# A change to a kernel

A Trainium2 kernel in Tile for eight cores. Each change is traced through the code before it is run; then its result is given, and at the end why.

## The inputs

From the reference program:

~~~python
D_MODEL = 1024
BATCH = 1
SEQ = 512
DEPTH = 2
D_MIX = D_MODEL
CONV_DIM = D_MIX // 2
CONV_GROUPS = 8
CONV_WIDTH = 31
GLA_HEADS = 4
GLA_VAL_DIM = D_MIX // 2
GLA_HEAD_V = GLA_VAL_DIM // GLA_HEADS
GLA_KEY_DIM = GLA_VAL_DIM // 2
GLA_HEAD_K = GLA_KEY_DIM // GLA_HEADS
GATE_RANK = 16
GATE_TAU = 16.0
GLA_CHUNK = 64
IN_COLS = 2 * CONV_DIM + 2 * GLA_KEY_DIM + 2 * GLA_VAL_DIM + GATE_RANK
MEM_LEN = 256
X_HEADS = 4
X_HEAD_DIM = D_MODEL // X_HEADS
D_FF = int(math.ceil(8 * D_MODEL / 3 / 256) * 256)
DEEPNORM_ALPHA = (2 * DEPTH) ** 0.25
DEEPNORM_BETA = (8 * DEPTH) ** -0.25
LN_EPS = 1e-5
kernel_name = "hybrid_conv_gla_deepnorm_trunk"
_drawn_inputs = setup_float32
def setup_float32(seed: int = 0) -> dict:
    key = jax.random.key(0)
    ks = jax.random.split(key, 24)
    nrm = lambda k, shape, scale: jax.random.normal(k, shape, jnp.float32) * scale
    gain = lambda k, shape: 1.0 + nrm(k, shape, 0.02)
    L = DEPTH
    return {
        "x": nrm(ks[0], (BATCH, SEQ, D_MODEL), 1.0),
        "mem": nrm(ks[1], (BATCH, MEM_LEN, D_MODEL), 1.0),
        "ln0_g": gain(ks[2], (D_MODEL,)),
        "ln0_b": nrm(ks[3], (D_MODEL,), 0.02),
        "w_in": nrm(ks[4], (L, D_MODEL, IN_COLS), D_MODEL ** -0.5),
        "w_a2": nrm(ks[5], (L, GATE_RANK, GLA_KEY_DIM), GATE_RANK ** -0.5),
        "b_a": nrm(ks[6], (L, GLA_KEY_DIM), 0.01),
        "conv_w": nrm(ks[7], (L, CONV_WIDTH, CONV_DIM), CONV_WIDTH ** -0.5),
        "conv_b": nrm(ks[8], (L, CONV_DIM), 0.02),
        "conv_ln_g": gain(ks[9], (L, CONV_DIM)),
        "conv_ln_b": nrm(ks[10], (L, CONV_DIM), 0.02),
        "gla_norm_g": gain(ks[11], (L, GLA_HEAD_V)),
        "w_mix_out": nrm(ks[12], (L, D_MIX, D_MODEL), DEEPNORM_BETA * D_MIX ** -0.5),
        "ln1_g": gain(ks[13], (L, D_MODEL)),
        "ln1_b": nrm(ks[14], (L, D_MODEL), 0.02),
        "w_xq": nrm(ks[15], (L, D_MODEL, D_MODEL), D_MODEL ** -0.5),
        "w_xkv": jnp.concatenate([
            nrm(ks[16], (L, D_MODEL, D_MODEL), D_MODEL ** -0.5),
            nrm(jax.random.fold_in(ks[16], 1), (L, D_MODEL, D_MODEL), DEEPNORM_BETA * D_MODEL ** -0.5)], axis=-1),
        "w_xo": nrm(ks[17], (L, D_MODEL, D_MODEL), DEEPNORM_BETA * D_MODEL ** -0.5),
        "ln2_g": gain(ks[18], (L, D_MODEL)),
        "ln2_b": nrm(ks[19], (L, D_MODEL), 0.02),
        "w_ffn_in": nrm(ks[20], (L, D_MODEL, 2 * D_FF), D_MODEL ** -0.5),
        "w_ffn_out": nrm(ks[21], (L, D_FF, D_MODEL), DEEPNORM_BETA * D_FF ** -0.5),
        "ln3_g": gain(ks[22], (L, D_MODEL)),
        "ln3_b": nrm(ks[23], (L, D_MODEL), 0.02),
    }
def setup_float32(seed=0):
    import zlib
    import numpy as np
    out = dict(_drawn_inputs(seed))
    spreads = {}
    factors = {'b_a': 8.0, 'conv_b': 6.678, 'conv_ln_g': 24.45, 'conv_ln_b': 24.628, 'gla_norm_g': 21.96}
    for name, (base, spread) in spreads.items():
        noise = np.random.default_rng([zlib.crc32(name.encode()), seed]).standard_normal(out[name].shape)
        drawn = base * np.exp(spread * noise) if base else spread * noise
        out[name] = __import__('jax').numpy.asarray(drawn.astype(out[name].dtype))
    for name, factor in factors.items():
        out[name] = (out[name] * factor).astype(out[name].dtype)
    return out
def setup_inputs():
    return {k: jnp.asarray(v).astype(jnp.bfloat16) for k, v in setup_float32(0).items()}
~~~

## The kernel

This version passes the check below. Parts that the changes do not touch are left out, as marked.

~~~python
import numpy as np
import concourse.bass as bass
import concourse.tile as tile
from concourse import mybir
BF = mybir.dt.bfloat16
F32 = mybir.dt.float32
AF = mybir.ActivationFunctionType
OP = mybir.AluOpType
AX = mybir.AxisListType
G8 = [list(range(8))]
D = 1024
T = 64
KT = 8
L = 2
ALPHA = float((2 * L) ** 0.25)
EPS = 1e-5
TAPS = 31
# ... lines 18 to 24 stand in the diff
    eight = ("core_a", "core_b", "hbm")
# ... lines 26 to 31 stand in the diff
    V, S, P, GP = nc.vector, nc.scalar, nc.tensor, nc.gpsimd
    out = outs[0]
    pid = nc.partition_id()
    lt = np.zeros((8, 128, 8), np.float32)
    for c in range(8):
        lt[c, :, :c] = 1.0
    lt_table = nc.inline_tensor(lt, "lt_table")
    def after(inst, dep, sync):
        cls = mybir.DependencyClass.Sync if sync else mybir.DependencyClass.NoSync
        tc.add_manual_dep(inst.ins, dep.ins.name, mybir.DependencyInfo(cls, mybir.DependencyReason.DATA),
                          reason="order")
    with (
        tc.sbuf_pool(name="wts", bufs=1) as wp,
        tc.sbuf_pool(name="cst", bufs=1) as cp,
        tc.sbuf_pool(name="act", bufs=1) as ap,
        tc.sbuf_pool(name="tmp", bufs=1) as tp,
        tc.psum_pool(name="ps", bufs=8) as pp,
    ):
        def ps(dtype=F32):
            n = 512 if dtype == F32 else 1024
            return pp.tile([128, n], dtype, tag="ps", name="ps")
# ... lines 53 to 58 left out
        def act(*a, **kw):
            i = S.activation(*a, **kw)
            after(i, last["tab"], False)
            last["fn"].append(i)
            return i
        table(LNEXP)
        chain = []
        def load(dst, src):
            i = nc.sync.dma_start(dst, src)
            if len(chain) >= DEPTH:
                after(i, chain[-DEPTH], True)
            chain.append(i)
# ... lines 71 to 75 left out
        for nm, n in (("ln0_g", 8), ("ln0_b", 8), ("b_a", 4)):
            s_ = ins[nm][:] if nm.startswith("ln0") else ins[nm][:, :].flatten()
# ... lines 78 to 84 left out
        rowsB = cp.tile([122, 128], BF, name="rowsB")
        ltm = cp.tile([128, 8], F32, name="ltm")
        def load_rows():
            r0 = 0
            for nm, n in (("conv_b", 8), ("conv_ln_g", 8), ("conv_ln_b", 8), ("gla_norm_g", 2), ("ln1_g", 16),
                          ("ln1_b", 16), ("ln2_g", 16), ("ln2_b", 16), ("ln3_g", 16), ("ln3_b", 16)):
                GP.dma_start(rowsB[r0:r0 + n, :], ins[nm][:, :].flatten().rearrange("(a b) -> a b", b=128))
                voff[nm] = 20 + r0
                r0 += n
            GP.dma_start(ltm[:], lt_table[bass.ds(pid, 1), :, :].rearrange("o p j -> (o p) j"))
        W = {}
        def load_w_in(l):
            t = wp.tile([128, KT, 2576], BF, tag="w_in", name="w_in")
            src = ins["w_in"][l].rearrange("(k p) c -> p k c", p=128)
            for i, (a, b) in enumerate(((512, 1024), (0, 512), (2048, 2576), (1024, 1536), (1536, 2048))):
                for k in (0, 4):
                    load(t[:, k:k + 4, a:b], src[:, k:k + 4, a:b])
            W["in", l] = t
        def load_sq(l, nm, key):
            t = wp.tile([128, KT, D], BF, tag=key, name=key)
            src = ins[nm][l].rearrange("(k p) c -> p k c", p=128)
# ... lines 106 to 117 stand in the diff
            for k in range(0, KT, 4):
                for gu in range(2):
                    load(t[:, gu, k:k + 4, :], src[:, k:k + 4, bass.ds(pid * FS + gu * FF, FS)])
            t2 = wp.tile([128, 3, D], BF, tag="wfo", name="wfo")
            load(t2[:, 0:2, :], ins["w_ffn_out"][l][0:256, :].rearrange("(k p) c -> p k c", p=128))
            load(t2[0:96, 2, :], ins["w_ffn_out"][l][256:352, :])
# ... lines 124 to 136 stand in the diff
        GP.affine_select(ident[:], ident[:], [[-1, 128]], OP.is_equal, 0.0, base=0, channel_multiplier=1)
        ones_d = cp.tile([128, 128], BF, name="ones_d")
        V.memset(ones_d[:], 1.0 / 1024)
        ident2 = cp.tile([128, 64], BF, name="ident2")
        V.memset(ident2[:], 1.0)
        for r in (slice(0, 64), slice(64, 128)):
            GP.affine_select(ident2[r], ident2[r], [[-1, 64]], OP.is_equal, 0.0, base=0, channel_multiplier=1)
        ones_c = cp.tile([128, 128], BF, name="ones_c")
        V.memset(ones_c[:], 1.0 / 512)
        ones_v = cp.tile([128, 128], BF, name="ones_v")
        V.memset(ones_v[:], 1.0 / 128)
        tri = cp.tile([128, 64], F32, name="tri")
        V.memset(tri[:], 1.0)
        for r in (slice(0, 64), slice(64, 128)):
            GP.affine_select(tri[r], tri[r], [[1, 64]], OP.is_ge, 0.0, base=0, channel_multiplier=-1)
        rst = cp.tile([128, 2, 64], F32, name="rst")
        V.memset(rst[:], 1.0)
        V.memset(rst[:, :, 0:1], 0.0)
# ... lines 155 to 160 stand in the diff
        cwt = cp.tile([128, 4, 62], BF, name="cwt")
        def pvec(nm, l, n):
            o = voff[nm] + l * n
            return prm[:, o:o + n]
        def halves(K):
            return [(0, K // 2), (K // 2, K)]
        def layer_norm(y, y2, K, ones, g, b, dst):
            st, st2 = ps(), ps()
            for k in range(K):
                P.matmul(st[:, 0:T], ones[:], y[:, k, :], start=(k == 0), stop=(k == K - 1))
            for k in range(K):
                P.matmul(st2[:, 0:T], ones[:], y2[:, k, :], start=(k == 0), stop=(k == K - 1))
            m2 = tp.tile([128, T], F32, tag="m2", name="m2")
            S.activation(m2[:], st[:, 0:T], AF.Square)
            d = tp.tile([128, K, T], F32, tag="lnd", name="d")
            V.tensor_tensor(d[:], y, st[:, 0:T].unsqueeze(1).broadcast_to([128, K, T]), OP.subtract)
            var = tp.tile([128, T], F32, tag="var", name="var")
            V.tensor_tensor(var[:], st2[:, 0:T], m2[:], OP.subtract)
            lv = tp.tile([128, T], F32, tag="lv", name="lv")
            act(lv[:], var[:], AF.Ln, bias=epsb[:])
            rs = tp.tile([128, T], F32, tag="rs", name="rs")
            act(rs[:], lv[:], AF.Exp, scale=-0.5)
            V.tensor_tensor(d[:], d[:], g.unsqueeze(2).broadcast_to([128, K, T]), OP.mult)
            z = tp.tile([128, K, T], BF, tag="lnz", name="z")
            for a, e in halves(K):
# ... lines 186 to 192 stand in the diff
                s = slice(4 * i, 4 * i + 4)
# ... lines 194 to 199 stand in the diff
            for hi, ks in enumerate(kh):
                for b in range(2):
                    for c in range(4):
                        for k in ks:
                            cc = b * 4 + c
                            P.matmul(o[b][:, c * T:(c + 1) * T], w[:, k, cc * 128:(cc + 1) * 128], x[:, k, :],
# ... lines 206 to 235 stand in the diff
            act(e[:], e[:], AF.Exp, scale=-1.0)
            act(e[:], e[:], AF.Ln, bias=1.0)
            s = tp.tile([128, 256], F32, tag="ss" + name, name="ss")
            act(s[:], e[:], AF.Exp, scale=-1.0)
            return s
        def mixer(l, h, dg, mid):
            w = W["in", l]
            c4 = lambda a: a.rearrange("p (c t) -> p c t", c=4)
            r3 = lambda a: a.rearrange("p (a t) -> p a t", a=2)
            def cols(o, c0):
                for c in range(4):
                    for k in range(KT):
                        P.matmul(o[:, c * T:(c + 1) * T], w[:, k, c0 + c * 128:c0 + (c + 1) * 128], h[:, k, :],
                                 start=(k == 0), stop=(k == KT - 1))
            bcg, bca, b3 = ps(), ps(), ps()
            cols(bcg, 512)
            cols(bca, 0)
            sc = sigmoid(bcg[:, 0:256], "c")
            ue = tp.tile([128, 4, HALO + T], BF, tag="ue", name="ue")
            pay1 = tp.tile([128, 4, HALO], BF, tag="pay1", name="pay1")
            V.tensor_tensor(pay1[:], c4(sc[:])[:, :, T - HALO:], c4(bca[:, 0:256])[:, :, T - HALO:], OP.mult)
            ga = ap.tile([128, 9, 4 * HALO], BF, tag="ga", name="ga")
            V.memset(ga[:, 0, :], 0.0)
            with tc.collective(replica_groups=G8, shared_outs=[ga[:, 1:9, :]], sems=1) as cc:
                (recv,) = cc.sems
                cc.remote_dma_broadcast_einops(ga[:, 1:9, :], pay1[:].rearrange("p c t -> p (c t)"), remote_sem=recv,
                                               repeat="R p f -> S p R f")
                cc.wait_inc(recv, 16, acquire=[ga[:, 1:9, :]])
            V.tensor_tensor(ue[:, :, HALO:], c4(sc[:]), c4(bca[:, 0:256]), OP.mult)
            br, bqk, bv = ps(), ps(), ps()
# ... lines 266 to 279 left out
            V.tensor_tensor(zs[:], r3(zp[:, 0:128]), pvec("b_a", l, 2).unsqueeze(2).broadcast_to([128, 2, T]), OP.add)
            za = tp.tile([128, 2, T], F32, tag="za", name="za")
            S.activation(za[:], zs[:], AF.Abs)
            act(za[:], za[:], AF.Exp, scale=-1.0)
            act(za[:], za[:], AF.Ln, bias=1.0)
            gg = tp.tile([128, 2, T], F32, tag="gg", name="gg")
            V.scalar_tensor_tensor(gg[:], zs[:], 0.0, za[:], OP.min, OP.subtract)
            bc = tp.tile([128, 2, T], F32, tag="bc", name="bc")
            V.tensor_tensor_scan(bc[:].rearrange("p a t -> p (a t)"), rst[:].rearrange("p a t -> p (a t)"),
                                 gg[:].rearrange("p a t -> p (a t)"), 0.0, OP.mult, OP.add)
            pay2 = tp.tile([128, 130], F32, tag="pay2", name="pay2")
            bl = pay2[:, 128:130]
            V.tensor_scalar(bl, bc[:, :, T - 1], 1.0 / 16, None, OP.mult)
            ee = tp.tile([128, 3, 2, T], F32, tag="ee", name="ee")
            for t in range(2):
                act(ee[:, 2, t, :], bc[:, t, :], AF.Exp, scale=-1.0 / 16, bias=bl[:, t:t + 1])
            act(ee[:, 0], bc[:], AF.Exp, scale=1.0 / 16)
            act(ee[:, 1], bc[:], AF.Exp, scale=-1.0 / 16)
            qe = tp.tile([128, 2, T], BF, tag="qe", name="qe")
# ... lines 299 to 304 stand in the diff
            for par in range(2):
                r = slice(par * 64, par * 64 + 64)
                for t in range(2):
# ... lines 308 to 313 stand in the diff
                for t in range(2):
                    P.matmul(up[r, t * 128:(t + 1) * 128], kt[r, t * 64:(t + 1) * 64], vv[r, t * 128:(t + 1) * 128],
                             start=True, stop=True)
            V.tensor_copy(pay2[:, 0:128].bitcast(BF), up[:, 0:256])
            gs = ap.tile([128, 8, 130], F32, tag="rcv", name="gs")
            with tc.collective(replica_groups=G8, shared_outs=[gs[:]], sems=1) as cc:
                (recv,) = cc.sems
                cc.remote_dma_broadcast_einops(gs[:], pay2[:], remote_sem=recv, repeat="R p f -> S p R f")
# ... lines 322 to 335 stand in the diff
                r = slice(par * 64, par * 64 + 64)
# ... lines 337 to 355 stand in the diff
            V.tensor_tensor(bm[:], blg, lt2, OP.mult)
            pr = tp.tile([128, 2, 8], F32, tag="pr", name="pr")
            V.tensor_tensor_scan(pr[:].rearrange("p a j -> p (a j)"), rst8[:].rearrange("p a j -> p (a j)"),
                                 bm[:].rearrange("p a j -> p (a j)"), 0.0, OP.mult, OP.add)
            V.tensor_tensor(bm[:], pr[:, :, 7:8].broadcast_to([128, 2, 8]), pr[:], OP.subtract)
            act(bm[:], bm[:], AF.Exp)
            V.tensor_tensor(bm[:], bm[:], lt2, OP.mult)
            qw = tp.tile([128, 2, 8, T], BF, tag="qw", name="qw")
            for t in range(2):
                V.tensor_tensor(qw[:, t], qe[:, t, :].unsqueeze(1).broadcast_to([128, 8, T]),
                                bm[:, t, :].unsqueeze(2).broadcast_to([128, 8, T]), OP.mult)
# ... lines 367 to 384 stand in the diff
            act(rsr[:], lvr[:], AF.Exp, scale=-0.5)
            og = tp.tile([128, 256], F32, tag="og", name="og")
# ... lines 387 to 418 stand in the diff
                tq = ps()
# ... lines 420 to 441 stand in the diff
            hf = ap.tile([128, 8, 512], BF, tag="hf", name="hf")
            with tc.collective(replica_groups=G8, shared_outs=[hf[:]], sems=1) as cc:
                (recv,) = cc.sems
# ... lines 445 to 450 stand in the diff
            hid = tp.tile([128, 3, 512], BF, tag="hid", name="hid")
            for i, (c0, n) in enumerate(HT):
                gp, upp = ps(), ps()
                for gu, o in ((0, gp), (1, upp)):
                    for k in range(KT):
                        P.matmul(o[0:n, :], wi[:, gu, k, c0:c0 + n], hv[:, :, k, :], start=(k == 0), stop=(k == KT - 1))
                sg = tp.tile([128, 512], BF, tag="sg", name="sg")
                act(sg[0:n, :], gp[0:n, :], AF.Silu)
                V.tensor_tensor(hid[0:n, i, :], sg[0:n, :], upp[0:n, :], OP.mult)
            table(LNEXP)
            snd = ap.tile([128, 8, 8, T], BF, tag="hf", name="snd")
            for c in range(8):
                o = ps()
                for i, (c0, n) in enumerate(HT):
                    P.matmul(o[:], wo[0:n, i, c * 128:(c + 1) * 128], hid[0:n, i, :], start=(i == 0), stop=(i == 2))
                if c % 2 == 0:
                    V.tensor_copy(snd[:, :, c, :], o[:].rearrange("p (s t) -> p s t", s=8))
                else:
                    S.activation(snd[:, :, c, :], o[:].rearrange("p (s t) -> p s t", s=8), AF.Copy)
            rcv = ap.tile([128, 8, 512], BF, tag="rcv", name="rcv")
            with tc.collective(replica_groups=G8, shared_outs=[rcv[:]], sems=1) as cc:
                (recv,) = cc.sems
# ... lines 473 to 479 stand in the diff
                    P.matmul(acc[b][:, 0:256], ident[:], rcv[:, r, b * 256:(b + 1) * 256], start=(r == 0), stop=(r == 7))
            h3 = ap.tile([128, KT, T], BF, tag="h", name="h")
            residual_norm([acc[0][:, 0:256], acc[1][:, 0:256]], h2, "ln3", l, h3)
            return h3
        xt = [ps(BF), ps(BF)]
        y0 = tp.tile([128, KT, T], BF, tag="y", name="y0")
        y02 = tp.tile([128, KT, T], BF, tag="lny2", name="y02")
        for b in range(2):
            for k in range(4):
                P.transpose(xt[b][:, k * T:(k + 1) * T], xrow[:, (4 * b + k) * 128:(4 * b + k + 1) * 128], ident[0:64, 0:64])
            sl = slice(4 * b, 4 * b + 4)
            V.tensor_copy(y0[:, sl].rearrange("p k t -> p (k t)"), xt[b][:, 0:256])
            S.activation(y02[:, sl].rearrange("p k t -> p (k t)"), xt[b][:, 0:256], AF.Square)
        pvA = ps(BF)
        P.transpose(pvA[:, 0:20], rowsA[:], ident[0:20, 0:20])
        V.tensor_copy(prm[:, 0:20], pvA[:, 0:20])
        h = ap.tile([128, KT, T], BF, tag="h", name="h")
        layer_norm(y0[:], y02[:], KT, ones_d, pvec("ln0_g", 0, 8), pvec("ln0_b", 0, 8), h[:])
        pvB = ps(BF)
# ... lines 499 to 501 left out
        def build_diag(l):
            dg = wp.tile([128, 4, TAPS, 64], BF, tag="dg", name="dg")
            for c in range(4):
                if l == 0 and c < 3:
                    for a, e in ((0, 16), (16, 31)):
                        n = e - a
                        V.tensor_tensor(dg[:, c, a:e, :], ident2[:].unsqueeze(1).broadcast_to([128, n, 64]),
                                        cwt[:, c, l * TAPS + a:l * TAPS + e].unsqueeze(2).broadcast_to([128, n, 64]),
                                        OP.mult)
                    continue
                for w0 in range(0, TAPS, 8):
                    n = min(8, TAPS - w0)
                    for hf_ in range(2):
                        r = slice(hf_ * 64, hf_ * 64 + 64)
                        src = cwt[r, c, l * TAPS + w0:l * TAPS + w0 + n].unsqueeze(2).broadcast_to([64, n, 64])
                        GP.affine_select(dg[r, c, w0:w0 + n, :], src, [[0, n], [-1, 64]], OP.is_equal, 0.0,
                                         base=0, channel_multiplier=1)
            return dg
        dg = build_diag(0)
# ... lines 521 to 543 stand in the diff
        fp = ps(BF)
# ... lines 545 to 551 stand in the diff
            (recv,) = cc.sems
            cc.remote_dma_broadcast_einops(ff[:], fo[:], remote_sem=recv, repeat="R p f -> S p R f")
            cc.wait_inc(recv, 16, acquire=[ff[:]])
        for hf_ in range(2):
            q = nc.sync if hf_ == 0 else nc.scalar
            q.dma_start(out[0].rearrange("(r p) d -> p r d", r=8)[:, :, hf_ * 512:(hf_ + 1) * 512],
                        ff[hf_ * 64:hf_ * 64 + 64])
~~~

## The check

Each version is built for the chip and then run in the instruction-level simulator with its race detector on. The run must end, and the outputs must be finite and agree with the reference within bounds. A version can fail by a data race, a semaphore race, a deadlock, NaN or inf, wrong values, a read of memory that it has not written, or a refusal by the build. The simulator fills memory that was never written with NaN and refuses most reads of bytes that still belong to an earlier tile. Tile gives a tile its slot at its first write; tiles of one tag take their slots in the order in which the code first writes them, while other ready work may be reordered; a deadlock over slots is found when the kernel is built.

## Change 1, to the kernel above

~~~diff
--- before.py
+++ after.py
@@ -18,7 +18,7 @@
 HALO = 30
 FF = 2816
 FS = FF // 8
-DEPTH = 3
+DEPTH = 2
 LNEXP = "natural_log_exp_and_others"
 SILU = "silu_and_others"
 def input_shard_spec():
@@ -26,6 +26,9 @@
     return {
         "x": (None, eight, None),
         "w_ffn_out": (None, eight, None),
+        "w_xq": (None, None, ("core_a", "core_b")),
+        "w_xo": (None, ("core_a", "core_b"), None),
+        "mem": (None, "hbm", None),
     }
 def kernel(tc, ins, outs):
     nc = tc.nc
@@ -106,12 +109,16 @@
             for k in range(0, KT, 2):
                 load(t[:, k:k + 2, :], src[:, k:k + 2, :])
             W[key, l] = t
-        def load_kv(l):
-            t = wp.tile([128, KT, 256], BF, tag="wkv", name="wkv")
+        def load_att(l):
+            hd = (pid // 2) * 256
+            t = wp.tile([128, 3, KT, 256], BF, tag="wkvq", name="wkvq")
             src = ins["w_xkv"][l].rearrange("(k p) c -> p k c", p=128)
-            load(t[:, :, 0:128], src[:, :, bass.ds(pid * 128, 128)])
-            load(t[:, :, 128:256], src[:, :, bass.ds(pid * 128 + 1024, 128)])
-            W["kv", l] = t
+            load(t[:, 0], src[:, :, bass.ds(hd, 256)])
+            load(t[:, 1], src[:, :, bass.ds(hd + 1024, 256)])
+            load(t[:, 2], ins["w_xq"][l].rearrange("(k p) c -> p k c", p=128))
+            t2 = wp.tile([128, 2, D], BF, tag="wo", name="wo")
+            load(t2[:], ins["w_xo"][l].rearrange("(d p) c -> p d c", p=128))
+            W["kvq", l], W["wo", l] = t, t2
         def load_ffn(l):
             t = wp.tile([128, 2, KT, FS], BF, tag="wfi", name="wfi")
             src = ins["w_ffn_in"][l].rearrange("(k p) c -> p k c", p=128)
@@ -124,13 +131,10 @@
             W["fi", l], W["fo", l] = t, t2
         load_rows()
         load_w_in(0)
-        memr = ap.tile([128, 2, D], BF, tag="hf", name="memr")
-        mem = [memr[:, i, :] for i in range(2)]
-        load(memr[:], ins["mem"][0].rearrange("(i p) d -> p i d", p=128))
-        load_kv(0)
+        memr = ap.tile([128, D], BF, tag="hf", name="memr")
+        load(memr[:], ins["mem"][0])
+        load_att(0)
         load_sq(0, "w_mix_out", "mx")
-        load_sq(0, "w_xq", "xq")
-        load_sq(0, "w_xo", "xo")
         load_ffn(0)
         ident = cp.tile([128, 128], BF, name="ident")
         V.memset(ident[:], 1.0)
@@ -155,6 +159,8 @@
         rst8 = cp.tile([128, 2, 8], F32, name="rst8")
         V.memset(rst8[:], 1.0)
         V.memset(rst8[:, :, 0:1], 0.0)
+        one1 = cp.tile([1, 1], F32, name="one1")
+        V.memset(one1[:], 1.0)
         epsb = cp.tile([128, 1], F32, name="epsb")
         V.memset(epsb[:], EPS)
         prm = cp.tile([128, 142], F32, name="prm")
@@ -186,7 +192,7 @@
                 n = e - a
                 V.tensor_tensor(z[:, a:e], d[:, a:e], rs[:].unsqueeze(1).broadcast_to([128, n, T]), OP.mult)
                 V.tensor_tensor(dst[:, a:e], z[:, a:e], b[:, a:e].unsqueeze(2).broadcast_to([128, n, T]), OP.add)
-        def residual_norm(mm, h, nm, l, dst):
+        def residual_sum(mm, h):
             y = tp.tile([128, KT, T], BF, tag="y", name="y")
             y2 = tp.tile([128, KT, T], BF, tag="lny2", name="y2")
             for i, o in enumerate(mm):
@@ -194,6 +200,9 @@
                 V.scalar_tensor_tensor(y[:, s].rearrange("p k t -> p (k t)"), h[:, s].rearrange("p k t -> p (k t)"),
                                        ALPHA, o, OP.mult, OP.add)
                 S.activation(y2[:, s].rearrange("p k t -> p (k t)"), y[:, s].rearrange("p k t -> p (k t)"), AF.Square)
+            return y, y2
+        def residual_norm(mm, h, nm, l, dst):
+            y, y2 = residual_sum(mm, h)
             layer_norm(y[:], y2[:], KT, ones_d, pvec(nm + "_g", l, 8), pvec(nm + "_b", l, 8), dst[:])
         def proj_T(w, x, kh=((0, 1, 2, 3), (4, 5, 6, 7))):
             o = [ps(), ps()]
@@ -206,30 +215,80 @@
                                      start=(hi == 0 and c == 0 and k == ks[0]),
                                      stop=(hi == 1 and c == 3 and k == ks[-1]))
             return [o[0][:, 0:256], o[1][:, 0:256]]
-        memT = ap.tile([128, KT, 256], BF, name="memT")
-        def make_kv(l):
-            w = W["kv", l]
+        memT = ap.tile([128, KT, 128], BF, name="memT")
+        def make_ab(l):
+            w, wo = W["kvq", l], W["wo", l]
             if l == 0:
-                for i in range(2):
-                    mt = ps(BF)
+                mt = ps(BF)
+                for k in range(KT):
+                    P.transpose(mt[:, k * 128:(k + 1) * 128], memr[:, k * 128:(k + 1) * 128], ident[:])
+                V.tensor_copy(memT[:], mt[:].rearrange("p (k m) -> p k m", k=KT))
+            o = ps()
+            for s_ in range(2):
+                for dt in range(2):
+                    j = 2 * s_ + dt
                     for k in range(KT):
-                        P.transpose(mt[:, k * 128:(k + 1) * 128], mem[i][:, k * 128:(k + 1) * 128], ident[:])
-                    V.tensor_copy(memT[:, :, i * 128:(i + 1) * 128], mt[:].rearrange("p (k m) -> p k m", k=KT))
-            o = ps()
+                        P.matmul(o[:, j * 128:(j + 1) * 128], w[:, s_, k, dt * 128:(dt + 1) * 128], memT[:, k, :],
+                                 start=(k == 0), stop=(k == KT - 1))
+            kvt = tp.tile([128, 4, 128], BF, tag="kvt", name="kvt")
+            S.activation(kvt[:].rearrange("p j m -> p (j m)"), o[:], AF.Copy)
+            wqT = tp.tile([128, 2, D], BF, tag="wqT", name="wqT")
+            for dt in range(2):
+                tq = ps(BF)
+                for k in range(KT):
+                    P.transpose(tq[:, k * 128:(k + 1) * 128], w[:, 2, k, dt * 128:(dt + 1) * 128], ident[:])
+                if dt == 0:
+                    V.tensor_copy(wqT[:, dt], tq[:])
+                else:
+                    S.activation(wqT[:, dt], tq[:], AF.Copy)
+            bb = tp.tile([128, KT], BF, tag="bb", name="bb")
+            V.tensor_copy(bb[:], pvec("ln1_b", l, 8))
+            g16 = tp.tile([128, KT], F32, tag="g16", name="g16")
+            V.tensor_scalar(g16[:], pvec("ln1_g", l, 8), 1.0 / 16, None, OP.mult)
+            pb = ps()
+            for dt in range(2):
+                for k in range(KT):
+                    P.matmul(pb[:, dt:dt + 1], w[:, 2, k, dt * 128:(dt + 1) * 128], bb[:, k:k + 1],
+                             start=(k == 0), stop=(k == KT - 1))
+            bq = tp.tile([128, 2], BF, tag="bq", name="bq")
+            V.tensor_scalar(bq[:], pb[:, 0:2], 1.0 / 16, None, OP.mult)
+            ag = tp.tile([128, KT, 128], BF, tag="ag", name="ag")
+            for b in range(2):
+                ao = ps()
+                for k in range(4):
+                    for dt in range(2):
+                        kk = 4 * b + k
+                        P.matmul(ao[:, k * 128:(k + 1) * 128], wqT[:, dt, kk * 128:(kk + 1) * 128], kvt[:, dt, :],
+                                 start=(dt == 0), stop=(dt == 1))
+                V.tensor_tensor(ag[:, 4 * b:4 * b + 4], ao[:].rearrange("p (k m) -> p k m", k=4),
+                                g16[:, 4 * b:4 * b + 4].unsqueeze(2).broadcast_to([128, 4, 128]), OP.mult)
+            am = ps()
             for k in range(KT):
-                P.matmul(o[:, 0:256], w[:, k, 0:128], memT[:, k, :], start=(k == 0), stop=(k == KT - 1))
-            for i in range(2):
-                for k in range(KT):
-                    P.matmul(o[:, 256 + i * 128:384 + i * 128], memT[:, k, i * 128:(i + 1) * 128],
-                             w[:, k, 128:256], start=(k == 0), stop=(k == KT - 1))
-            mine = ap.tile([128, 512], BF, tag="kvm", name="kvm")
-            S.activation(mine[:], o[:], AF.Copy)
-            full = ap.tile([128, 8, 512], BF, tag="kv", name="kv")
-            with tc.collective(replica_groups=G8, shared_outs=[full[:]], sems=1) as cc:
+                P.matmul(am[:, 0:128], ones_d[:], ag[:, k, :], start=(k == 0), stop=(k == KT - 1))
+            for dt in range(2):
+                P.matmul(pb[0:1, 128:256], bq[:, dt:dt + 1], kvt[:, dt, :], start=(dt == 0), stop=(dt == 1))
+            payA = ap.tile([128, 9, 128], BF, tag="payA", name="payA")
+            V.memset(payA[:, 8, :], 0.0)
+            S.activation(payA[0:1, 8, :], pb[0:1, 128:256], AF.Copy)
+            V.tensor_tensor(payA[:, 0:8], ag[:], am[:, 0:128].unsqueeze(1).broadcast_to([128, KT, 128]), OP.subtract)
+            A = ap.tile([128, 8, 9 * 128], BF, tag="A", name="A")
+            with tc.collective(replica_groups=G8, shared_outs=[A[:]], sems=1) as cc:
                 (recv,) = cc.sems
-                cc.remote_dma_broadcast_einops(full[:], mine[:], remote_sem=recv, repeat="R p f -> S p R f")
-                cc.wait_inc(recv, 16, acquire=[full[:]])
-            return full
+                cc.remote_dma_broadcast_einops(A[:], payA[:].rearrange("p k m -> p (k m)"), remote_sem=recv,
+                                               repeat="R p f -> S p R f")
+                cc.wait_inc(recv, 16, acquire=[A[:]])
+            payB = ap.tile([128, D], BF, tag="payB", name="payB")
+            for b in range(2):
+                bo = ps()
+                for dt in range(2):
+                    P.matmul(bo[:], kvt[:, 2 + dt, :], wo[:, dt, b * 512:(b + 1) * 512], start=(dt == 0), stop=(dt == 1))
+                S.activation(payB[:, b * 512:(b + 1) * 512], bo[:], AF.Copy)
+            B = ap.tile([128, 8, D], BF, tag="B", name="B")
+            with tc.collective(replica_groups=G8, shared_outs=[B[:]], sems=1) as cc:
+                (recv,) = cc.sems
+                cc.remote_dma_broadcast_einops(B[:], payB[:], remote_sem=recv, repeat="R p f -> S p R f")
+                cc.wait_inc(recv, 16, acquire=[B[:]])
+            return A, B
         def sigmoid(src, name):
             e = tp.tile([128, 256], F32, tag="sg" + name, name="sg")
             V.tensor_scalar(e[:], src, -40.0, None, OP.max)
@@ -299,6 +358,15 @@
             ke = tp.tile([128, 2, T], BF, tag="ke", name="ke")
             kd = tp.tile([128, 2, T], BF, tag="kd", name="kd")
             V.tensor_tensor(kd[:], ee[:, 2], r3(bqk[:, 128:256]), OP.mult)
+            V.tensor_copy(ue[:, :, 0:HALO], ga[:, bass.ds(pid, 1), :].rearrange("p o (c t) -> p (o c) t", c=4))
+            cv = ps()
+            def conv(c):
+                for j in range(TAPS):
+                    for hf_ in range(2):
+                        r = slice(hf_ * 64, hf_ * 64 + 64)
+                        P.matmul(cv[r, c * T:(c + 1) * T], dg[r, c, j, :], ue[r, c, j:j + T],
+                                 start=(j == 0), stop=(j == TAPS - 1))
+            conv(0)
             vv = tp.tile([128, 256], BF, tag="vv", name="vv")
             S.activation(vv[:], bv[:, 0:256], AF.Copy)
             kp = ps(BF)
@@ -308,6 +376,7 @@
                     P.transpose(kp[r, t * 64:(t + 1) * 64], kd[r, t, :], ident[r, r])
             kt = tp.tile([128, 128], BF, tag="kt", name="kt")
             V.tensor_copy(kt[:], kp[:, 0:128])
+            conv(1)
             up = ps()
             for par in range(2):
                 r = slice(par * 64, par * 64 + 64)
@@ -322,14 +391,7 @@
                 cc.wait_inc(recv, 16, acquire=[gs[:]])
             V.scalar_tensor_tensor(qe[:], ee[:, 0], 0.125, r3(bqk[:, 0:128]), OP.mult, OP.mult)
             V.tensor_tensor(ke[:], ee[:, 1], r3(bqk[:, 128:256]), OP.mult)
-            V.tensor_copy(ue[:, :, 0:HALO], ga[:, bass.ds(pid, 1), :].rearrange("p o (c t) -> p (o c) t", c=4))
-            cv = ps()
-            for c in range(4):
-                for j in range(TAPS):
-                    for hf_ in range(2):
-                        r = slice(hf_ * 64, hf_ * 64 + 64)
-                        P.matmul(cv[r, c * T:(c + 1) * T], dg[r, c, j, :], ue[r, c, j:j + T],
-                                 start=(j == 0), stop=(j == TAPS - 1))
+            conv(2)
             am = tp.tile([128, 2, T], BF, tag="am", name="am")
             at = ps()
             for par in range(2):
@@ -337,19 +399,11 @@
                 for t in range(2):
                     P.matmul(at[r, t * T:(t + 1) * T], ke[r, t, :], qe[r, t, :], start=True, stop=True)
             V.tensor_tensor(am[:], r3(at[:, 0:128]), tri[:].unsqueeze(1).broadcast_to([128, 2, T]), OP.mult)
-            sr = sigmoid(br[:, 0:256], "r")
-            rg = tp.tile([128, 256], BF, tag="rg", name="rg")
-            V.tensor_tensor(rg[:], sr[:], br[:, 0:256], OP.mult)
-            mid()
+            conv(3)
             cy = tp.tile([128, 4, T], BF, tag="cy", name="cy")
             cy2 = tp.tile([128, 4, T], BF, tag="cy2", name="cy2")
             V.tensor_tensor(cy[:], c4(cv[:, 0:256]), pvec("conv_b", l, 4).unsqueeze(2).broadcast_to([128, 4, T]), OP.add)
             S.activation(cy2[:], cy[:], AF.Square)
-            mixT = tp.tile([128, 8, T], BF, tag="mixT", name="mixT")
-            cn = tp.tile([128, 4, T], F32, tag="cn", name="cn")
-            layer_norm(cy[:], cy2[:], 4, ones_c, pvec("conv_ln_g", l, 4), pvec("conv_ln_b", l, 4), cn[:])
-            sn = sigmoid(cn[:].rearrange("p c t -> p (c t)"), "c")
-            V.tensor_tensor(mixT[:, 0:4, :], c4(sn[:]), cn[:], OP.mult)
             bm = tp.tile([128, 2, 8], F32, tag="bm", name="bm")
             blg = gs[:, :, 128:130].rearrange("p j a -> p a j")
             lt2 = ltm[:].unsqueeze(1).broadcast_to([128, 2, 8])
@@ -367,18 +421,29 @@
             osb = tp.tile([128, 4, T], BF, tag="osb", name="osb")
             o2 = tp.tile([128, 4, T], BF, tag="o2", name="o2")
             gsb = gs[:, :, 0:128].bitcast(BF)
+            oos = [ps(), ps()]
+            for t in range(2):
+                for j in range(9):
+                    for par in range(2):
+                        r = slice(par * 64, par * 64 + 64)
+                        sl = oos[par][:, t * T:(t + 1) * T]
+                        if j == 0:
+                            P.matmul(sl, vv[r, t * 128:(t + 1) * 128], am[r, t, :], start=True, stop=False)
+                        else:
+                            P.matmul(sl, gsb[r, j - 1, t * 128:(t + 1) * 128], qw[r, t, j - 1, :], start=False, stop=(j == 8))
             for par in range(2):
-                r = slice(par * 64, par * 64 + 64)
-                oo = ps()
-                for t in range(2):
-                    sl = oo[:, t * T:(t + 1) * T]
-                    P.matmul(sl, vv[r, t * 128:(t + 1) * 128], am[r, t, :], start=True, stop=False)
-                    for j in range(8):
-                        P.matmul(sl, gsb[r, j, t * 128:(t + 1) * 128], qw[r, t, j, :], start=False, stop=(j == 7))
-                V.tensor_copy(osb[:, par::2, :], r3(oo[:, 0:128]))
-                S.activation(o2[:, par::2, :], r3(oo[:, 0:128]), AF.Square)
+                V.tensor_copy(osb[:, par::2, :], r3(oos[par][:, 0:128]))
+                S.activation(o2[:, par::2, :], r3(oos[par][:, 0:128]), AF.Square)
+            mixT = tp.tile([128, 8, T], BF, tag="mixT", name="mixT")
+            cn = tp.tile([128, 4, T], F32, tag="cn", name="cn")
+            layer_norm(cy[:], cy2[:], 4, ones_c, pvec("conv_ln_g", l, 4), pvec("conv_ln_b", l, 4), cn[:])
             ms = ps()
             P.matmul(ms[:, 0:256], ones_v[:], o2[:].rearrange("p a t -> p (a t)"), start=True, stop=True)
+            sn = sigmoid(cn[:].rearrange("p c t -> p (c t)"), "c")
+            V.tensor_tensor(mixT[:, 0:4, :], c4(sn[:]), cn[:], OP.mult)
+            sr = sigmoid(br[:, 0:256], "r")
+            rg = tp.tile([128, 256], BF, tag="rg", name="rg")
+            V.tensor_tensor(rg[:], sr[:], br[:, 0:256], OP.mult)
             lvr = tp.tile([128, 256], F32, tag="lvr", name="lvr")
             act(lvr[:], ms[:, 0:256], AF.Ln, bias=epsb[:])
             rsr = tp.tile([128, 256], F32, tag="rsr", name="rsr")
@@ -387,32 +452,53 @@
             V.scalar_tensor_tensor(og[:], osb[:].rearrange("p a t -> p (a t)"), pvec("gla_norm_g", l, 1), rg[:],
                                    OP.mult, OP.mult)
             V.tensor_tensor(mixT[:, 4:8, :].rearrange("p a t -> p (a t)"), og[:], rsr[:], OP.mult)
+            mid()
             mm = proj_T(W["mx", l], mixT, ((4, 5, 6, 7), (0, 1, 2, 3)))
-            h1 = ap.tile([128, KT, T], BF, tag="h1", name="h1")
-            residual_norm(mm, h, "ln1", l, h1)
-            return h1
-        def attention(l, h1, kv):
-            qp = proj_T(W["xq", l], h1)
-            q = tp.tile([128, 8, T], BF, tag="q", name="q")
-            for i in range(2):
-                V.tensor_copy(q[:, 4 * i:4 * i + 4].rearrange("p k t -> p (k t)"), qp[i])
+            return residual_sum(mm, h)
+        def attention(l, y, y2, A, B):
             mx = tp.tile([128, 2], F32, tag="mx", name="mx")
             pe = tp.tile([128, 2, 256], BF, tag="pe", name="pe")
             sm = tp.tile([128, 2], F32, tag="sm", name="sm")
             dr = tp.tile([128, 2, 128], BF, tag="dr", name="dr")
             pT = tp.tile([128, 2, 2, 128], BF, tag="pT", name="pT")
-            o = tp.tile([128, 8, T], BF, tag="o", name="o")
+            sc = [ps(), ps()]
+            halfs = (slice(0, 64), slice(64, 128))
+            def scores(a):
+                for k in range(KT):
+                    for half in range(2):
+                        r = 4 * half + 2 * a
+                        P.matmul(sc[a][halfs[half], 0:256], y[:, k, :], A[:, r:r + 2, k * 128:(k + 1) * 128],
+                                 start=(k == 0), stop=False)
+            scores(0)
+            st, st2 = ps(), ps()
+            for k in range(KT):
+                P.matmul(st[:, 0:T], ones_d[:], y[:, k, :], start=(k == 0), stop=(k == KT - 1))
+            for k in range(KT):
+                P.matmul(st2[:, 0:T], ones_d[:], y2[:, k, :], start=(k == 0), stop=(k == KT - 1))
+            scores(1)
+            m2 = tp.tile([128, T], F32, tag="m2", name="m2")
+            S.activation(m2[:], st[:, 0:T], AF.Square)
+            var = tp.tile([128, T], F32, tag="var", name="var")
+            V.tensor_tensor(var[:], st2[:, 0:T], m2[:], OP.subtract)
+            lv = tp.tile([128, T], F32, tag="lv", name="lv")
+            act(lv[:], var[:], AF.Ln, bias=epsb[:])
+            sd = tp.tile([1, T], BF, tag="sd", name="sd")
+            act(sd[:], lv[0:1, :], AF.Exp, scale=0.5)
+            rs = tp.tile([128, T], F32, tag="rs", name="rs")
+            act(rs[:], lv[:], AF.Exp, scale=-0.5)
             for a in range(2):
-                sc = ps()
                 for half in range(2):
-                    for d in range(2):
-                        c = 4 * a + 2 * half + d
-                        P.matmul(sc[half * 64:half * 64 + 64, 0:256], q[:, c, :], kv[:, c, 0:256],
-                                 start=(d == 0), stop=(d == 1))
-                V.tensor_reduce(mx[:, a:a + 1], sc[:, 0:256], AX.X, OP.max)
-                V.tensor_scalar(mx[:, a:a + 1], mx[:, a:a + 1], -1.0 / 16, None, OP.mult)
-                act(pe[:, a, :], sc[:, 0:256], AF.Exp, scale=1.0 / 16, bias=mx[:, a:a + 1],
-                             accum_out=sm[:, a:a + 1])
+                    r = 4 * half + 2 * a
+                    P.matmul(sc[a][halfs[half], 0:256], sd[:], A[0:1, r:r + 2, 1024:1152], start=False, stop=True)
+            lc = st
+            for half in range(2):
+                P.matmul(lc[halfs[half], 128:129], rs[0:1, :], one1[:], start=True, stop=True)
+            rc = tp.tile([128, 1], F32, tag="rc", name="rc")
+            V.tensor_copy(rc[:], lc[:, 128:129])
+            for a in range(2):
+                V.tensor_reduce(mx[:, a:a + 1], sc[a][:, 0:256], AX.X, OP.max)
+                V.tensor_scalar(mx[:, a:a + 1], mx[:, a:a + 1], rc[:], -1.0, OP.mult, OP.mult)
+                act(pe[:, a, :], sc[a][:, 0:256], AF.Exp, scale=rc[:], bias=mx[:, a:a + 1], accum_out=sm[:, a:a + 1])
             for a in range(2):
                 V.reciprocal(sm[:, a:a + 1], sm[:, a:a + 1])
                 V.tensor_scalar(dr[:, a, :], ident[:], sm[:, a:a + 1], None, OP.mult)
@@ -420,22 +506,29 @@
                 for i in range(2):
                     P.matmul(tq[:, i * 128:(i + 1) * 128], pe[:, a, i * 128:(i + 1) * 128], dr[:, a, :],
                              start=True, stop=True)
-                V.tensor_copy(pT[:, a].rearrange("p i t -> p (i t)"), tq[:, 0:256])
-                op = ps()
-                for half in range(2):
-                    for d in range(2):
-                        j = 2 * half + d
-                        c = 4 * a + j
-                        for i in range(2):
-                            P.matmul(op[:, j * T:(j + 1) * T], kv[:, c, 256 + i * 128:384 + i * 128],
-                                     pT[:, a, i, half * 64:half * 64 + 64], start=(i == 0), stop=(i == 1))
                 if a == 0:
-                    S.activation(o[:, 0:4].rearrange("p k t -> p (k t)"), op[:, 0:256], AF.Copy)
+                    S.activation(pT[:, a].rearrange("p i t -> p (i t)"), tq[:, 0:256], AF.Copy)
                 else:
-                    V.tensor_copy(o[:, 4:8].rearrange("p k t -> p (k t)"), op[:, 0:256])
-            xo = proj_T(W["xo", l], o)
+                    V.tensor_copy(pT[:, a].rearrange("p i t -> p (i t)"), tq[:, 0:256])
+            h1 = ap.tile([128, KT, T], BF, tag="h1", name="h1")
+            d = tp.tile([128, KT, T], F32, tag="lnd", name="d")
+            V.tensor_tensor(d[:], y[:], st[:, 0:T].unsqueeze(1).broadcast_to([128, KT, T]), OP.subtract)
+            V.tensor_tensor(d[:], d[:], pvec("ln1_g", l, 8).unsqueeze(2).broadcast_to([128, KT, T]), OP.mult)
+            V.tensor_tensor(d[:], d[:], rs[:].unsqueeze(1).broadcast_to([128, KT, T]), OP.mult)
+            V.tensor_tensor(h1[:], d[:], pvec("ln1_b", l, 8).unsqueeze(2).broadcast_to([128, KT, T]), OP.add)
+            xo = [ps(), ps()]
+            for a in range(2):
+                for b in range(2):
+                    for c in range(4):
+                        for half in range(2):
+                            for i in range(2):
+                                k = 4 * half + 2 * a + i
+                                c0 = (4 * b + c) * 128
+                                P.matmul(xo[b][:, c * T:(c + 1) * T], B[:, k, c0:c0 + 128],
+                                         pT[:, a, i, halfs[half]], start=(a == 0 and c == 0 and half == 0 and i == 0),
+                                         stop=(a == 1 and c == 3 and half == 1 and i == 1))
             h2 = ap.tile([128, KT, T], BF, tag="h2", name="h2")
-            residual_norm(xo, h1, "ln2", l, h2)
+            residual_norm([xo[0][:, 0:256], xo[1][:, 0:256]], h1, "ln2", l, h2)
             return h2
         HT = ((0, 128), (128, 128), (256, 96))
         def ffn(l, h2, mid):
@@ -445,6 +538,7 @@
                 cc.remote_dma_broadcast_einops(hf[:], h2[:].rearrange("p k t -> p (k t)"), remote_sem=recv,
                                                repeat="R p f -> S p R f")
                 cc.wait_inc(recv, 16, acquire=[hf[:]])
+            mid()
             table(SILU)
             hv = hf[:].rearrange("p r (k t) -> p r k t", k=KT)
             wi, wo = W["fi", l], W["fo", l]
@@ -473,7 +567,6 @@
                 cc.remote_dma_broadcast_einops(rcv[:], snd[:].rearrange("p s c t -> p s (c t)"), remote_sem=recv,
                                                rearrange="R p S f -> S p R f")
                 cc.wait_inc(recv, 16, acquire=[rcv[:]])
-            mid()
             acc = [ps(), ps()]
             for b in range(2):
                 for r in range(8):
@@ -521,23 +614,15 @@
         pvC = ps(BF)
         P.transpose(pvC[:, 0:122], rowsB[:], ident[0:122, 0:122])
         V.tensor_copy(prm[:, 20:142], pvC[:, 0:122])
-        nxt = {}
-        def mid_mixer():
-            if "kv" not in nxt:
-                nxt["kv"] = make_kv(0)
-        def mid_ffn0():
-            nxt["kv"] = make_kv(1)
+        AB = {}
         for l in range(L):
-            h1 = mixer(l, h, dg, mid_mixer)
+            y, y2 = mixer(l, h, dg, (lambda: AB.update({0: make_ab(0)})) if l == 0 else (lambda: None))
             if l + 1 < L:
+                load_att(l + 1)
                 load_w_in(l + 1)
                 load_sq(l + 1, "w_mix_out", "mx")
-                load_kv(l + 1)
-            h2 = attention(l, h1, nxt["kv"])
-            if l + 1 < L:
-                load_sq(l + 1, "w_xq", "xq")
-                load_sq(l + 1, "w_xo", "xo")
-            h = ffn(l, h2, mid_ffn0 if l == 0 else (lambda: None))
+            h2 = attention(l, y, y2, *AB[l])
+            h = ffn(l, h2, (lambda: AB.update({1: make_ab(1)})) if l == 0 else (lambda: None))
             if l + 1 < L:
                 load_ffn(l + 1)
                 dg = build_diag(l + 1)
@@ -545,7 +630,7 @@
         for k in range(KT):
             hf_, c = k // 4, k % 4
             P.transpose(fp[hf_ * 64:hf_ * 64 + 64, c * 128:(c + 1) * 128], h[:, k, :], ident[:])
-        fo = ap.tile([128, 512], BF, tag="kvm", name="fo")
+        fo = ap.tile([128, 512], BF, name="fo")
         V.tensor_copy(fo[:], fp[:, 0:512])
         ff = ap.tile([128, 8, 512], BF, tag="hf", name="ff")
         with tc.collective(replica_groups=G8, shared_outs=[ff[:]], sems=1) as cc:
~~~

### Trace

1. The diff in order.
 - `DEPTH` goes from 3 to 2. The shard spec gains `w_xq`, `w_xo`, `mem`.
 - `load_kv` becomes `load_att`: tags `wkvq` [128,3,8,256] and `wo` [128,2,1024]. Tags `wkv`, `xq`, `xo` go. `memr` shrinks to [128,1024].
 - `one1` [1,1] F32 is added. `residual_sum` is split off.
 - `make_kv` becomes `make_ab`: `memT` halved, new `kvt`, `wqT`, `bb`, `g16`, `ag`, `payA`, `A`, `payB`, `B`, with two collectives.
 - `conv(c)` is spread through the mixer. `oos` uses two banks. The convolution norm, `sr` and `mid()` move later.
 - Attention is rewritten around `y`, `A`, `B`, with `sd`, `rc`, and `lc = st`.
 - `mid()` in `ffn` moves up, the driver is reordered, and `fo` leaves tag `kvm`.

2. `DEPTH`: load i depends on `chain[-DEPTH]`, always an earlier load. A smaller depth only throttles and makes no cycle.

3. Shards: do `load(memr[:], ins["mem"][0])` and `load(t[:, 2], ...)` fit? With `hbm` of 2 and the other axes making 4, `mem` has 128 rows, `w_xq` 256 columns, `w_xo` 256 rows. `hd = (pid // 2) * 256` gives 0, 0, 256, ..., 768, so `hd + 1024` ends at 2048, in range. Core r then holds head r//2 and memory half r%2, given that `hbm` is the minor axis, as the order of `eight` suggests.

4. Algebra of `A`. `ag` is Wq·K times `ln1_g`/16, and `am` through `ones_d` (1/1024) is its mean over 1024 features. y·(ag − am) equals (y − mu)·ag. Row 8 carries b·Wq·K/16, multiplied by `sd` = exp(0.5·ln(var+eps)) = 1/rs. Scaling by `rc` = rs restores the score. Only partition 0 of row 8 is used, and it is written by `S.activation(payA[0:1, 8, :], ...)` after the memset.

5. Score indices: `r = 4 * half + 2 * a`. (a,half) = (0,0): r=0, head 0; (0,1): r=4, head 2; (1,1): r=6, head 3. Columns 0..127 are memory half 0 and 128..255 half 1. In the output, `k = 4 * half + 2 * a + i` picks head 2·half+a, half i, matching `pe[:, a, i * 128:...]`. The mapping is consistent.

6. PSUM bits in `scores`: each half starts at k==0 on its own quadrants; k=3 and k=7 add; the K=1 matmul adds with `start=False`. No other group starts in `sc[a]` between. In `xo`, `start` is true only at a=0, c=0, half=0, i=0; columns of c=1..3 find clear bits and overwrite, and a=1 adds. The Trainium skill on PSUM describes this single-first_mm idiom as working on disjoint columns.

7. `lc = st`: the start at column 128 clears bits in that bank. Is `st[:, 0:T]`, read later for `d`, damaged? Bits are cleared, not data, and no later matmul adds to those columns. In `pb`, columns 0..1 and 128..255 likewise hold closed groups.

8. `oos`: par 0 and par 1 use different row halves and different banks. For each bank t=0 closes at j=8 before t=1 starts. `conv` halves go to different quadrants of `cv`, each with its own start at j=0.

9. PSUM slots: is eight exceeded? At `cv` the printed tiles still needed are `br`, `bqk`, `bv`, `cv`; at `up`, `br`, `bqk`, `cv`, `up`. At `ms`, `br`, `st`, `st2`, `ms` and perhaps `oos`. In attention: `sc` two, `st`, `st2`, then `tq`, then `xo`. All below eight; lines 266 to 279 are left out.

10. SBUF reuse: tag `hf` goes `memr`, `hf`, `snd`, `hf`, `snd`, `ff`; `memr` is last read in `make_ab(0)`, before the first `hf`. Tags `y`, `rs`, `lnd` are last read before `residual_norm` for ln2 takes them. `load_att(1)` comes after `make_ab(0)` and before `make_ab(1)`. `A` of layer 1 is written after attention 0. No slot cycle appears.

11. Operands: `rs[0:1, :]` with `one1` is F32 with F32, on partition 0. `rc` is a [128,1] F32 pointer scalar and activation scale. `sd` and `A` are both BF16.

12. Space: the change removes xq and xo (32768) but adds gathered `A` and `B`. Bytes per partition, one slot per tag.
 - wts: w_in 41216, mx 16384, wkvq 12288, wo 4096, dg 15872, wfi 11264, wfo 6144 = 107264.
 - act: memT 2048, hf 8192, rcv 8192, ga 2160, h/h1/h2 3072, payA 2304, A 18432, payB 2048, B 16384, fo 1024 = 63856.

13. tmp:
 - y, lny2 2048; m2, var, lv, rs 1024; lnd 2048; lnz 1024; the four sigmoid tiles 4096: 10240.
 - ue 752, pay1 240, za, gg, bc 1536, pay2 520, ee 1536, qe, ke, kd 768, vv 512, kt 256, am 256: 6376.
 - cy, cy2 1024, mixT 1024, cn 1024, bm, pr 128, qw 2048, osb, o2 1024, lvr, rsr, og 3072, rg 512: 9856.
 - mx, sm 16, pe 1024, dr 512, pT 1024, sd 128, rc 4: 2708.
 - kvt 1024, wqT 4096, bb 16, g16 32, ag 2048, hid 3072, sg 1024: 11312.
 - Total 40492, without `zs`, whose declaration is left out.

14. cst: rowsB 256, ltm 32, ident, ones_d, ones_c, ones_v, tri 1280, ident2 128, rst 512, rst8 64, one1 and epsb 8, prm 568, cwt 496 = 3344. The sum of printed tiles is 107264 + 63856 + 40492 + 3344 = 214956, before padding and before `xrow` (64 × 1024 values used), `rowsA`, `zs` and the gate weights.

15. The limit: the Trainium skill's SBUF page gives 224 KiB active less 16 KiB descriptor scratch, about 208 KiB = 212992. The printed tiles alone exceed it by 1964 bytes; `xrow` at 2048 and `rowsA` at 256, if held as BF16 in SBUF under tags of their own, bring the excess above 4000.

16. Does the same sum admit the passing version? Its wts is 107264 − 16384 + 36864 = 127744. Its act is 34928. Its tmp is 40492 − 7216 − 132 + 2048 = 35192. Its cst is 3340. Total 201204, leaving 11788 for unseen tiles. So the count is consistent with a passing parent, and the change adds 13752 bytes, which is more than that room even if nothing were unseen.

17. Weighing: the arithmetic, indices, bits and slot order close. The remaining fault is capacity: `A` and `B` at 34816 bytes outweigh the removed `xq` and `xo` at 32768. An allocation refusal would come at build, before any run. The doubt is the word "about" in the usable size. The forecast is that the build refuses for lack of SBUF.

Verdict before the run: the build refuses it (chance of passing: 27 in 100).

### Result

The version was refused by the build.

~~~text
ValueError: Not enough space for pool "tmp" with 40.34375 kb per partition, max_allocated=0 in MemoryType.SB. There was 35.125 kb per partition left
Pool allocated at kernel.py:59
~~~

## Trying a fix

Steps 15 to 17 found this fault: pool "tmp" asks 40.34375 kb where 35.125 kb is left, 5344 bytes too much. The patch pairs tiles never live together: `hid` with `wqT`, `ag` with `qw`, `kvt` with `pT`. That frees 6144 bytes and keeps the change.

~~~diff
--- before.py
+++ after.py
@@ -231,5 +231,5 @@
                         P.matmul(o[:, j * 128:(j + 1) * 128], w[:, s_, k, dt * 128:(dt + 1) * 128], memT[:, k, :],
                                  start=(k == 0), stop=(k == KT - 1))
-            kvt = tp.tile([128, 4, 128], BF, tag="kvt", name="kvt")
+            kvt = tp.tile([128, 4, 128], BF, tag="pT", name="kvt")
             S.activation(kvt[:].rearrange("p j m -> p (j m)"), o[:], AF.Copy)
             wqT = tp.tile([128, 2, D], BF, tag="wqT", name="wqT")
@@ -253,5 +253,5 @@
             bq = tp.tile([128, 2], BF, tag="bq", name="bq")
             V.tensor_scalar(bq[:], pb[:, 0:2], 1.0 / 16, None, OP.mult)
-            ag = tp.tile([128, KT, 128], BF, tag="ag", name="ag")
+            ag = tp.tile([128, KT, 128], BF, tag="qw", name="ag")
             for b in range(2):
                 ao = ps()
@@ -543,5 +543,5 @@
             hv = hf[:].rearrange("p r (k t) -> p r k t", k=KT)
             wi, wo = W["fi", l], W["fo", l]
-            hid = tp.tile([128, 3, 512], BF, tag="hid", name="hid")
+            hid = tp.tile([128, 3, 512], BF, tag="wqT", name="hid")
             for i, (c0, n) in enumerate(HT):
                 gp, upp = ps(), ps()
~~~

The pool should fall to 34.34375 kb, 800 bytes under what is left. Each pair is used in sequence: `qw` ends before `mid()`, `pT` lies between the two `make_ab` calls, and `hid` follows `mid()` in `ffn`. The added waits point backwards, so no slot cycle should form. A hidden race or a wrong value in the rewritten attention and its two gathers is the main risk. Chance of passing: 76 in 100.

The patched version passed the check.

The run confirms that the pool now fits and that nothing hidden fails the check; the patched version was not run on a chip. No run tested one hunk alone; by the sizes, any two of the three pairings free at most 5120 bytes, less than the 5344 needed. It cures the fault, as the demand itself falls. It gives up overlap: `hid` must wait for the last reads of `wqT`. "`pT` lies between the two `make_ab` calls" holds for layer 0 only; layer 1's comes after both.

## Why change 1 failed

In this kernel's pools, with `bufs=1` and no `offset=`, each tag costs one slot the size of its largest tile, and distinct tags never overlap in space even when their tiles never live together. That rule comes from the pools' `bufs=1` and Tile's tag sharing; the limit comes from the message. Counted over the printed tiles, the change shrinks `wts` by 20480 bytes and grows `act` by 28928, `tmp` by 5304 and `cst` by 4. The other pools therefore leave less room for a `tmp` that asks for more.

On a chip. The build refuses this version, so no program exists and nothing reaches a chip.

The trace in hindsight. The forecast was right. Step 16 decided it: the change adds more than the room that the passing version had left, so the doubt about unseen tiles no longer mattered.

Step 13 is false in "Total 40492, without `zs`": it leaves out the printed `bq`, 4 bytes, so the printed total is 40496. Step 14's 214956 becomes 214960, step 15's 1964 becomes 1968, and step 16's 13752 becomes 13756.

Only the "above 4000" of step 15 rested on `xrow` and `rowsA`, whose declarations are not printed; step 9 left lines 266 to 279 open. The refusal settles the doubt about "about 208 KiB" for this version only, and no race, value or slot order in steps 2 to 11. The patched version keeps the lines that those steps weigh, apart from three tags, and it passed, so none of those lines fails the check.

To carry over. When a change adds tiles under new tags or enlarges them, add up each pool's tags in bytes, each tag as its largest tile times `bufs`, and compare the net growth over all pools with the room that the passing version had left.
